# A change to a kernel

A Trainium2 kernel in raw Bass. Each change is traced through the code before it is run; then its result is given, and at the end why.

## The inputs

From the reference program:

~~~python
D_MODEL = 1024
BATCH = 1
SEQ = 256
DEPTH = 2
HEAD_DIM = 64
EPS = 1e-6
A_HEADS = 8
A_PATTERNS = ((128, 1), (512, 4), (2048, 16))
B_Q_HEADS = 8
B_KV_HEADS = 2
B_GROUP = B_Q_HEADS // B_KV_HEADS
B_WINDOW = 128
ATTN_BLOCK = 128
ROPE_THETA = 500000.0
ROT_DIM = HEAD_DIM // 4
C_HEADS = 8
C_KEY_DIM = D_MODEL // C_HEADS
C_VAL_DIM = D_MODEL // C_HEADS
C_CHUNK = 64
D_FF = (7 * D_MODEL) // 2
N_EXPERTS = 8
TOP_K = 2
MOE_BLOCK = 128
N_EVEN = (DEPTH + 1) // 2
N_ODD = DEPTH // 2
A_WIDTH = A_HEADS * HEAD_DIM
B_Q_WIDTH = B_Q_HEADS * HEAD_DIM
B_KV_WIDTH = B_KV_HEADS * HEAD_DIM
IN_ATTN = 3 * A_WIDTH + B_Q_WIDTH + 2 * B_KV_WIDTH
MIX_ATTN = A_WIDTH + B_Q_WIDTH
C_K_WIDTH = C_HEADS * C_KEY_DIM
C_V_WIDTH = C_HEADS * C_VAL_DIM
IN_REC = 2 * C_K_WIDTH + 2 * C_V_WIDTH
kernel_name = "hybrid_dilated_swa_hgrn2_moe"
~~~

The reference program's inputs, by name, type and shape:

~~~text
x: float32 [1, 256, 1024]
positions: int32 [1, 256]
g_mix: float32 [2, 1024]
g_ffn: float32 [2, 1024]
g_final: float32 [1024]
w_in_attn: float32 [1, 1024, 2304]
w_out_attn: float32 [1, 1024, 1024]
attn_sinks: float32 [1, 8]
w_in_rec: float32 [1, 1024, 4096]
rec_lower_bounds: float32 [2, 1024]
rec_norm_g: float32 [1, 1024]
w_out_rec: float32 [1, 1024, 1024]
w_gate_dense: float32 [1, 1024, 3584]
w_up_dense: float32 [1, 1024, 3584]
w_down_dense: float32 [1, 3584, 1024]
w_router: float32 [1, 1024, 8]
w_gate_moe: float32 [1, 8, 1024, 3584]
w_up_moe: float32 [1, 8, 1024, 3584]
w_down_moe: float32 [1, 8, 3584, 1024]
~~~

## The kernel

This version passes the check below. Parts that the changes do not touch are left out, as marked.

~~~python
from contextlib import ExitStack
import numpy as np
import concourse.bass as bass
from concourse import mybir
ALU = mybir.AluOpType
ACT = mybir.ActivationFunctionType
AX = mybir.AxisListType
F32 = mybir.dt.float32
F32R = mybir.dt.float32r
I32 = mybir.dt.int32
U32 = mybir.dt.uint32
U8 = mybir.dt.uint8
P = 128
TT = 2
TOK = P * TT
D = 1024
# ... lines 17 to 19 left out
AH, BH, KVH = 8, 8, 2
# ... lines 21 to 23 left out
CH = 8
# ... lines 25 to 28 left out
BLK = 512
RAW = 7
SPL = 3
FB = FF // BLK
FCH = FF // P
FFN_UNITS = 4 * FB + FCH // 2
LEAD = RAW + SPL
AHEAD = 3
LEVELS = 7
BIG = 3.0e38
# ... lines 39 to 45 stand in the diff
FILLER = {0: (6, 0), 1: (6, 1), 2: (7, 0), 3: (7, 1), 4: (8, 0), 5: (8, 1),
# ... lines 47 to 53 stand in the diff
    def at(self, key, less=0):
        c = self.count.get(key, 0) - less
        p = self.per.get(key, 0)
        return c if self.var is None or not p else self.var * p + c
# ... lines 58 to 67 left out
def spread(ap, dim, n):
    shape = list(ap.shape)
    assert shape[dim] == 1
    shape[dim] = n
    return ap.broadcast_to(shape)
def col_blocks(w, c0, n):
    v = w.rearrange("(k p) f -> p k f", p=P)
    return [v[:, h * 4:h * 4 + 4, c0:c0 + n] for h in range(2)]
def build(nc, x, positions, g_mix, g_ffn, g_final, w_in_attn, w_out_attn, attn_sinks, w_in_rec,
# ... lines 77 to 79 left out
    with ctx:
        def sb(name, shape, dt=F32):
            return ctx.enter_context(nc.sbuf_tensor(name, shape, dt))
        def sem(name):
            return ctx.enter_context(nc.semaphore(name))
# ... lines 85 to 87 left out
        X = sb("X", [P, TT, D])
        U = sb("U", [P, TT, D])
        t_hi = sb("t_hi", [P, KC, TOK], F32R)
        t_lo = sb("t_lo", [P, KC, TOK], F32R)
        h_hi = sb("h_hi", [P, 2, BLK], F32R)
        h_lo = sb("h_lo", [P, 2, BLK], F32R)
        work = sb("work", [P, 13312])
        ident = sb("ident", [P, P])
        tri = sb("tri", [P, P])
        ones = sb("ones", [P, P])
        slots = sb("slots", [P, P])
        iota8 = sb("iota8", [P, 8])
        lev_mask = sb("lev_mask", [P, LEVELS, P], U8)
# ... lines 101 to 103 left out
        posi = sb("posi", [P, TT], I32)
        posf = sb("posf", [P, TT])
        rope = sb("rope", [P, 8, TT, 8])
# ... lines 107 to 113 stand in the diff
        wr_hi, wr_lo = wr16[:, :, 0:NE], wr16[:, :, NE:2 * NE]
        ST = sb("ST", [P, TOK])
        lgT = sb("lgT", [2 * NE, TOK])
# ... lines 117 to 130 left out
        bank = [ctx.enter_context(nc.psum_tensor(f"bank{i}", [P, BLK], F32)) for i in range(8)]
# ... lines 132 to 144 left out
        qT = w_at(0, 2048)
        kT = w_at(2048, 2048)
        fT = w_at(4096, 2048)
        aT = w_at(8192, 2048)
        aX = w_at(10240, 1024)
        V = w_at(11264, 2048).rearrange("p (t n) -> p t n", t=TT)
        sq = w_at(0, 2048).rearrange("p (s n) -> p s n", s=4)
# ... lines 152 to 166 left out
        def proj_place(nb, t, src):
            first = (0, AH, 28, 2 * AH, 2 * AH + BH)[nb]
# ... lines 169 to 178 left out
        unit_done = sem("unit_done")
        full = [sem(f"full{i}") for i in range(8)]
        free = [sem(f"free{i}") for i in range(8)]
# ... lines 182 to 193 left out
        roped = sem("roped")
        mx_ready, ex_ready = sem("mx_ready"), sem("ex_ready")
        p_ready, pv_done, oh_done = sem("p_ready"), sem("pv_done"), sem("oh_done")
# ... lines 197 to 203 stand in the diff
        hh_done = sem("hh_done")
        wr_hi_d, wr_split = sem("wr_hi_d"), sem("wr_split")
        rt_d, rt_e = sem("rt_d"), sem("rt_e")
# ... lines 207 to 215 left out
        stream = []
        for nb in range(4):
            stream += col_blocks(wa, nb * BLK, BLK)
        stream += [wa.rearrange("(k p) f -> p k f", p=P)[:, :, 4 * BLK:4 * BLK + 256]]
        out_a = [col_blocks(w_out_attn[0], nb * BLK, BLK) for nb in range(2)]
        stream += [out_a[nb][h] for h in range(2) for nb in range(2)]
        for b in range(FB):
            stream += col_blocks(w_gate_dense[0], b * BLK, BLK) + col_blocks(w_up_dense[0], b * BLK, BLK)
        down = w_down_dense[0].rearrange("(u k p) n -> p u k n", p=P, k=2)
        stream += [down[:, u] for u in range(FCH // 2)]
        narrow = wrr.rearrange("(k p) f -> p k f", p=P)
        for first in (D, 0):
            stream += [narrow[:, :, first + 256 * j:first + 256 * j + 256] for j in range(4)]
# ... lines 229 to 236 stand in the diff
        FULLS = {GATE + 1: 1, UP + 1: 1, TR: 4, TR + 1: 3}
        ROUND = dict([(f"fill{b}", c) for b, c in FILLS.items()] + [(f"full{b}", c) for b, c in FULLS.items()],
# ... lines 239 to 245 stand in the diff
        def _(sp):
            n = Tally()
            xv = x[0].rearrange("(t p) d -> p t d", p=P)
            sp.dma_start(X[:, 0, :], xv[:, 0, :]).then_inc(x_in, 16)
            sp.dma_start(rows[0:16, :], g_mix.rearrange("l (k p) -> (l k) p", p=P)).then_inc(small_in, 16)
            sp.dma_start(rows[16:32, :], g_ffn.rearrange("l (k p) -> (l k) p", p=P)).then_inc(small_in, 16)
            sp.dma_start(X[:, 1, :], xv[:, 1, :]).then_inc(x_in, 16)
            sp.dma_start(rows[32:40, :], rec_norm_g.rearrange("l (k p) -> (l k) p", p=P)).then_inc(small_in, 16)
            sp.dma_start(rows[40:56, :], rec_lower_bounds.rearrange("l (k p) -> (l k) p", p=P)).then_inc(small_in, 16)
            def load(src, k):
                seen = n.step("unit")
                if k >= RAW:
                    sp.wait_ge(lo_done, n.at("unit", RAW))
# ... lines 259 to 268 left out
            uv = w_up_moe[0].rearrange("e (k p) f -> p e k f", p=P)
# ... lines 270 to 295 left out
        def _(pool):
            pool.memset(ident[:], 0.0).then_inc(pool_seq, 1)
            pool.memset(tri[:], 1.0).then_inc(pool_seq, 1)
            pool.memset(ones[:], 1.0).then_inc(consts, 1)
            pool.memset(epsc[:, 0:1], EPS).then_inc(consts, 1)
            pool.memset(epsc[:, 1:2], float(np.pi / 2)).then_inc(consts, 1)
# ... lines 302 to 315 left out
            pool.wait_ge(unit_done, 20)
# ... lines 317 to 324 left out
            for hf in range(2):
                pool.wait_ge(fg_done, 4 * (hf + 1))
                for lev in range(1, LEVELS):
                    w = 1024 >> (lev - 1)
                    below = tot[lev - 1][:, hf * w:(hf + 1) * w].rearrange("p (n two) -> p n two", two=2)
                    if lev > 1:
# ... lines 331 to 341 stand in the diff
                    pool.tensor_tensor(kv[:, :, 0, :], kv[:, :, 0, :], spread(tv[:, :, 1, :], 2, half),
                                       ALU.mult).then_inc(kr_done, 1)
            pool.wait_ge(rows_set, 1)
            pool.wait_ge(u_done, TT)
            pool.wait_ge(y_stored, 16)
            for t in range(TT):
                for r in range(2):
                    pool.indirect_dma_start(out=sent, out_offset=bass.IndirectOffsetOnAxis(ap=row_to[:, t, r:r + 1], axis=0),
                                            in_=U[:, t, :], in_offset=None).then_inc(rows_sent, 16)
# ... lines 351 to 355 left out
            with pool.Fori(0, before) as i:
                pool.wait_ge(unit_done, i * FFN_UNITS + (U0 + 4 * FB + 1 - FFN_UNITS))
                pool.dma_start(xrow, sent_v[:, bass.ds(i + 1, 1), :]).then_inc(row_block, 16)
                pool.wait_ge(free[YB], i + Y_FREED[0] + 1)
                pool.wait_ge(free[YB + 1], i + Y_FREED[1] + 1)
                pool.dma_start(done_v[:, bass.ds(i, 1), :], ybuf).then_inc(y_stored, 16)
            pool.wait_ge(unit_done, before * FFN_UNITS + (U0 + 4 * FB + 1 - FFN_UNITS))
# ... lines 363 to 372 left out
        def _(act):
            n = Tally()
            def link(ins):
                ins.then_inc(act_seq, 1)
                act.wait_ge(act_seq, n.step("seq"))
            def wait_full(b):
                n.step(f"fill{b}")
                act.wait_ge(full[b], n.step(f"full{b}"))
            def wait_units(k, *banks):
                saw_product(*banks)
                act.wait_ge(unit_done, unit_at(k))
            def unit_at(k):
                return k if n.var is None else n.var * FFN_UNITS + k
            def saw_product(*banks):
                for b in banks:
                    n.step(f"fill{b}")
            def drained(*banks):
                for b in banks:
                    act.wait_ge(free[b], n.at(f"fill{b}"))
            def saw(*banks):
                for b in banks:
                    n.step(f"fill{b}")
                    n.step(f"full{b}")
            def split_to(k):
                while n.count.get("u", 0) < k:
                    u = n.count["u"] = n.count.get("u", 0) + 1
                    n.step("unit")
                    r = (u - 1) % RAW
                    act.wait_ge(loaded[r], n.step(f"loaded{r}", 16))
                    if u > SPL:
                        act.wait_ge(unit_done, n.at("unit", SPL))
                    act.activation(w_hi[:, (u - 1) % SPL, :], raw[:, r, :], ACT.Copy).then_inc(hi_done, 1)
# ... lines 405 to 408 left out
            act.dma_start(wr[:], w_router[0].rearrange("(k p) e -> p k e", p=P)).then_inc(wr_in, 16)
            def rms(k):
                for t in range(TT):
# ... lines 412 to 419 stand in the diff
                    for c in range(2):
                        k = 2 * j + c
                        act.activation(t_hi[:, k, :], bank[TB[j]][:, c * TOK:(c + 1) * TOK], ACT.Copy,
                                       scale=col[:, gain + k:gain + k + 1]).then_inc(th_done, 1)
            saw(4)
            act.wait_ge(consts, 12)
            act.activation(epsc[:, 3:4], epsc[:, 0:1], ACT.Copy)
            act.wait_ge(free[4], 1)
            t_hi_part(0, first=0)
            split_to(SPL)
# ... lines 430 to 435 left out
            act.activation(rope[:, 6, :, :], rope[:, 4, :, :], ACT.Sin, scale=-1.0,
                           bias=epsc[:, 1:2]).then_inc(rope_s, 1)
            act.wait_ge(wr_in, 16)
            act.activation(wr_hi, wr[:], ACT.Copy).then_inc(wr_hi_d, 1)
            def place(nb, b):
                to, src = proj_place(nb, 0, bank[b])
                act.activation(to, src, ACT.Copy, scale=ss[:, 0, 4:5]).then_inc(free[b], 1)
# ... lines 443 to 463 left out
            for s in range(AH + BH + 3):
# ... lines 465 to 480 left out
                if s < AH + BH:
# ... lines 482 to 484 left out
                    act.activation(sc[:, k, 0:P], sc[:, k, 0:P], ACT.Exp, scale=SCALE,
                                   bias=att[:, k, 2:3], accum_out=att[:, k, 4:5]).then_inc(ex_ready, 1)
                    act.activation(sc[:, k, P:3 * P], sc[:, k, P:3 * P], ACT.Exp, scale=SCALE,
                                   bias=att[:, k, 3:4], accum_out=att[:, k, 5:6]).then_inc(ex_ready, 1)
                    if g:
                        act.activation(att[:, k, 8:10], att[:, k, 10:12], ACT.Exp,
                                       scale=SCALE).then_inc(ex_ready, 1)
# ... lines 492 to 495 left out
                if s == 6:
                    wait_units(9, 3)
                    for t in range(TT):
                        to, src = proj_place(4, t, bank[3][:, t * 256:(t + 1) * 256])
                        ins = act.activation(to, src, ACT.Copy, scale=ss[:, 0, 4 + t:5 + t])
                    ins.then_inc(free[3], 1)
                if s in SPLIT_AT:
                    split_to(SPLIT_AT[s])
            def out_proj(base, banks):
                split_to(base + 4)
                saw_product(*banks[0], *banks[1])
            def next_stage(k, gain, base, x_banks):
# ... lines 508 to 511 left out
                drained(*x_banks)
# ... lines 513 to 516 left out
            def ffn_dense(base):
                for b in range(FB):
                    split_to(base + 4 * b + 5)
                    wait_units(base + 4 * b + 2, GATE, GATE + 1)
                    for t in range(TT):
                        act.activation(H[:, t, b * BLK:(b + 1) * BLK], bank[GATE + t][:], ACT.Silu,
                                       scale=ss[:, 1, 4 + t:5 + t]).then_inc(free[GATE + t], 1)
# ... lines 524 to 531 left out
                saw_product(GATE, GATE + 1, YB, YB + 1)
# ... lines 533 to 537 left out
            saw(7)
            for j in range(4):
                split_to(55 + j + 1 + SPL)
                saw_product(j)
                drained(j)
                act.activation(fT[:, j * BLK:(j + 1) * BLK], fT[:, j * BLK:(j + 1) * BLK],
                               ACT.Sigmoid).then_inc(sg_done, 1)
            for j in range(4):
                split_to(59 + j + 1 + SPL)
                saw_product(4 + j)
# ... lines 548 to 577 stand in the diff
            act.dma_start(gf[:], g_final.rearrange("(o n) -> o n", o=1).broadcast_to([P, D])).then_inc(gf_in, 16)
            saw(5, 4, 5)
            act.wait_ge(rt_d, 1)
            act.activation(rt[:, 5, :, 0:1], rt[:, 4, :, 0:1], ACT.Exp).then_inc(rt_e, 1)
            def gather_hi():
                for m, b in enumerate((GATE + 1, UP + 1)):
                    wait_full(b)
                    for c in range(4):
                        k = 4 * m + c
                        act.activation(t_hi[:, k, 0:CAP], bank[b][:, c * P:(c + 1) * P], ACT.Copy,
                                       scale=col[:, 24 + k:25 + k]).then_inc(th_done, 1)
# ... lines 589 to 593 left out
            assert (n.count[f"fill{YB}"], n.count[f"fill{YB + 1}"]) == Y_FREED
            nr = act.value_load(nrounds[0:1, 0:1], min_val=NE, max_val=2 * NE)
            with act.Fori(0, nr) as i:
# ... lines 597 to 614 left out
                act.activation(ybuf[:, 0:BLK], bank[YB][:], ACT.Copy).then_inc(free[YB], 1)
# ... lines 616 to 618 left out
            for t in range(TT):
                saw(*LAST[t])
                drained(*LAST[t])
                link(act.activation(U[:, t, :], X[:, t, :], ACT.Square, accum_out=ss[:, 4, t:t + 1]))
                act.activation(ss[:, 4, 2 + t:3 + t], ss[:, 4, t:t + 1], ACT.Sqrt, scale=1.0 / D,
                               bias=epsc[:, 0:1]).then_inc(sq_done, 1)
        @block.vector
        def _(dve):
            n = Tally()
            def link(ins):
                ins.then_inc(dve_seq, 1)
                dve.wait_ge(dve_seq, n.step("seq"))
            def wait_full(b):
                n.step(f"fill{b}")
                dve.wait_ge(full[b], n.step(f"full{b}"))
            def wait_units(k, *banks):
                saw_product(*banks)
                dve.wait_ge(unit_done, unit_at(k))
            def unit_at(k):
                return k if n.var is None else n.var * FFN_UNITS + k
            def saw_product(*banks):
                for b in banks:
                    n.step(f"fill{b}")
            def drained(*banks):
                for b in banks:
                    dve.wait_ge(free[b], n.at(f"fill{b}"))
            def saw(*banks):
                for b in banks:
                    n.step(f"fill{b}")
                    n.step(f"full{b}")
            def split_to(k):
                while n.count.get("u", 0) < k:
                    u = n.count["u"] = n.count.get("u", 0) + 1
                    dve.wait_ge(hi_done, n.step("unit"))
                    s, r = (u - 1) % SPL, (u - 1) % RAW
                    dve.tensor_tensor(w_lo[:, s, :], raw[:, r, :], w_hi[:, s, :].bitcast(F32),
                                      ALU.subtract).then_inc(lo_done, 1)
            def inverse_rms(k):
# ... lines 657 to 664 stand in the diff
                    dve.wait_ge(th_done, n.step("th", 2))
                    for c in range(2):
                        k = 2 * j + c
                        ins = dve.scalar_tensor_tensor(
                            t_lo[:, k, :], bank[TB[j]][:, c * TOK:(c + 1) * TOK], col[:, gain + k:gain + k + 1],
                            t_hi[:, k, :].bitcast(F32), ALU.mult, ALU.subtract)
                        if c == 1:
                            ins.then_inc(free[TB[j]], 1)
# ... lines 673 to 686 left out
            dve.wait_ge(full[4], 1)
# ... lines 688 to 767 left out
            drained(0, 1, 2, 3)
# ... lines 769 to 780 left out
            for s in range(AH + BH + 3):
# ... lines 782 to 786 left out
                if s < AH + BH:
                    k, g = s % 3, s >= AH
                    if s >= 3:
                        dve.wait_ge(full[PB], n.at(f"full{PB}"))
                    wait_full(SB[s % 2])
                    bias, b = biasB if g else biasA, SB[s % 2]
# ... lines 793 to 795 left out
                    dve.tensor_tensor_reduce(out=sc[:, k, P:3 * P], in0=bank[b][:, P:3 * P], in1=bias[:, P:3 * P],
                                             scale=1.0, scalar=-BIG, op0=ALU.add, op1=ALU.max,
# ... lines 798 to 800 left out
                    drained(b)
# ... lines 802 to 831 left out
                if s == 6:
                    saw_product(3)
                    drained(3, 6, 7)
# ... lines 835 to 837 left out
            def out_proj(base, banks, last):
                split_to(base + 4)
                for nb in range(2):
                    wait_units(base + last[nb] + 1, *banks[nb])
                    for t in range(TT):
                        add_to_x(t, nb, banks[nb][t])
                    if nb == 0:
                        split_to(base + 4 + 2)
# ... lines 846 to 857 left out
            def h_block(b, t, up_bank, gate_bank, rs=None):
                drained(gate_bank)
# ... lines 860 to 897 left out
            drained(7)
# ... lines 899 to 904 left out
            for j in range(4):
# ... lines 906 to 908 left out
                for c in range(2):
                    hd = 2 * j + c
                    fc = fT[:, hd * TOK:(hd + 1) * TOK]
                    link(dve.tensor_scalar(fc, fc, lbc[:, 6, hd:hd + 1], lbc[:, 5, hd:hd + 1], ALU.mult, ALU.add))
                    dve.tensor_scalar(kT[:, hd * TOK:(hd + 1) * TOK], fc, -1.0, 1.0, ALU.mult,
                                      ALU.add).then_inc(fg_done, 1)
            for j in range(4):
                split_to(59 + j + 1 + SPL)
                scale_rows(qT, 59, j, 4 + j)
                dve.wait_ge(sg_done, 4 + j + 1)
                js = slice(j * BLK, (j + 1) * BLK)
                if j == 0:
                    dve.wait_ge(zeroed, 16 * ZEROED)
                    dve.wait_ge(y_stored, 16)
                dve.tensor_tensor(aT[:, js], qT[:, js], kT[:, js], ALU.mult).then_inc(qk_done, 1)
# ... lines 924 to 940 stand in the diff
                half = 1 << i
                qv = qT[:, hf * 1024:(hf + 1) * 1024].rearrange("p (n two h) -> p n two h", two=2, h=half)
                tv = tot[i][:, hf * (1024 >> i):(hf + 1) * (1024 >> i)].rearrange(
                    "p (n two o) -> p n two o", two=2, o=1)
                dve.tensor_tensor(qv[:, :, 1, :], qv[:, :, 1, :], spread(tv[:, :, 0, :], 2, half),
                                  ALU.mult).then_inc(qp_done, 1)
                at = aT[:, hf * 1024:(hf + 1) * 1024].rearrange("p (a n two h) -> p a n two h", a=8, two=2, h=half)
                mk = lev_mask[:, i, :].rearrange("p (a n two h) -> p a n two h", a=1, two=2, h=half)
# ... lines 949 to 993 stand in the diff
            inverse_rms(3)
            R = [rt[:, i] for i in range(12)]
            wait_full(5)
            dve.tensor_copy(R[0], bank[5][:, 0:16].rearrange("p (t e) -> p t e", t=TT)).then_inc(free[5], 1)
            drained(5)
# ... lines 999 to 1017 left out
            for t in range(TT):
                dve.tensor_scalar(U[:, t, :], X[:, t, :], ss[:, 3, 4 + t:5 + t], None, ALU.mult).then_inc(u_done, 1)
# ... lines 1020 to 1023 left out
            drained(4)
# ... lines 1025 to 1028 left out
            dve.reduce_max(cnt[:, 0:1], bank[5][:, 16:24], AX.X).then_inc(free[5], 1)
            drained(5)
# ... lines 1031 to 1059 left out
            def gather_lo():
                for m, b in enumerate((GATE + 1, UP + 1)):
                    wait_full(b)
                    dve.wait_ge(th_done, n.step("th", 4))
                    for c in range(4):
                        k = 4 * m + c
                        ins = dve.scalar_tensor_tensor(
                            t_lo[:, k, 0:CAP], bank[b][:, c * P:(c + 1) * P], col[:, 24 + k:25 + k],
                            t_hi[:, k, 0:CAP].bitcast(F32), ALU.mult, ALU.subtract)
                    ins.then_inc(free[b], 1)
# ... lines 1070 to 1084 left out
            with dve.Fori(0, nr) as i:
# ... lines 1086 to 1102 left out
                dve.tensor_copy(ybuf[:, BLK:D], bank[YB + 1][:]).then_inc(free[YB + 1], 1)
# ... lines 1104 to 1115 left out
            for t in range(TT):
                drained(*LAST[t])
# ... lines 1118 to 1122 left out
        def _(pe):
            n = Tally()
            def open_bank(b):
                last = n.at(f"fill{b}")
                n.step(f"fill{b}")
                if not (isinstance(last, int) and last == 0):
                    pe.wait_ge(free[b], last)
            def drained(*banks):
                for b in banks:
                    pe.wait_ge(free[b], n.at(f"fill{b}"))
            def unit():
                s = n.count.get("u", 0) % SPL
                n.count["u"] = n.count.get("u", 0) + 1
                pe.wait_ge(lo_done, n.step("unit"))
                return s
            def triple(o, lh, ll, rh, rl, start, stop):
# ... lines 1139 to 1146 stand in the diff
                    for c in range(2):
                        for t in range(TT):
                            k = 2 * j + c
                            last = pe.transpose(bank[TB[j]][:, c * TOK + t * P:c * TOK + (t + 1) * P],
                                                rows_of[:, t, k * P:(k + 1) * P], ident[:])
                    last.then_inc(full[TB[j]], 1)
            def cols_block(banks, tiles, n_cols=BLK, units=2, fresh=()):
                for b in banks:
                    open_bank(b)
                for h in range(units):
                    if fresh:
                        drained(*fresh[h * len(fresh) // 2:(h + 1) * len(fresh) // 2])
                    col_unit(banks, tiles, h, units, n_cols)
            def col_unit(banks, tiles, h, units, n_cols=BLK):
                s = unit()
                for t in range(tiles):
                    last = col_half(banks, t, h, units, s, n_cols)
                last.then_inc(unit_done, 1)
            def col_half(banks, t, h, units, s, n_cols=BLK, mixed=False):
                per = KC // units
                for k in range(per):
                    kk = h * per + k
                    wsl = slice(k * n_cols, (k + 1) * n_cols)
                    a_hi, a_lo = t_hi[:, kk, :], t_lo[:, kk, :]
                    if mixed:
                        a_hi, a_lo = outputs_at(t_hi, h_hi, kk), outputs_at(t_lo, h_lo, kk)
                    last = triple(bank[banks[t]][:, 0:n_cols], a_hi[:, t * P:(t + 1) * P],
                                  a_lo[:, t * P:(t + 1) * P], w_hi[:, s, wsl], w_lo[:, s, wsl],
                                  kk == 0, kk == KC - 1)
                return last
# ... lines 1177 to 1179 left out
            pe.transpose(bank[4][:, 0:56], rows[:], ident[0:56, 0:56]).then_inc(full[4], 1)
            pe.wait_ge(x_in, 16 * TT)
            transposes(X)
            def qk_transposes(j):
# ... lines 1184 to 1189 left out
                last.then_inc(full[QKT[j]], 1)
# ... lines 1191 to 1199 left out
            def filler(s):
# ... lines 1201 to 1215 left out
                else:
                    if u == 9 and t == 0:
                        drained(VB[(AH // 2 - 1) % 2])
                    open_bank(OUT_A[u - 9][t])
                    last = col_half(OUT_A[u - 9], t, 0, 2, slot[0], mixed=True)
                if t == 1:
                    last.then_inc(unit_done, 1)
            def scores(h):
# ... lines 1224 to 1227 left out
                if h == 0:
                    drained(*QKT[0:4])
                if h == AH:
                    drained(*QKT[4:7])
# ... lines 1232 to 1235 left out
                pe.matmul(bank[b][:, P:3 * P], qkT[pr, qc, P:TOK], qkT[pr, kc, :], start=True,
                          stop=True).then_inc(full[b], 1)
            slot = [0]
            for s in range(AH + BH + 3):
                if s < AH + BH and s != AH:
                    scores(s)
                if 0 <= s - 3 < AH + BH:
# ... lines 1243 to 1245 left out
                    if h == 0:
                        drained(4, 5)
                    drained(PB)
# ... lines 1249 to 1254 left out
                if 0 <= s - 2 < AH + BH:
# ... lines 1256 to 1261 left out
                    last.then_inc(full[PB], 1)
# ... lines 1263 to 1270 left out
            drained(*VB)
            for nb in range(2):
                col_unit(OUT_A[nb], TT, 1, 2)
            def hidden_transposes(g, tiles):
# ... lines 1275 to 1281 left out
                last.then_inc(full[TR + g % 2], 1)
            def down_units(g, tiles, ybanks, groups):
                drained(TR + g % 2)
                per = 4 // tiles
                for u in range(per // 2):
                    s = unit()
                    for c in range(2):
                        cc = u * 2 + c
                        for t in range(tiles):
                            for m in range(2):
                                hs = slice((cc * tiles + t) * P, (cc * tiles + t + 1) * P)
# ... lines 1293 to 1296 left out
                    last.then_inc(unit_done, 1)
# ... lines 1298 to 1306 left out
            for g in range(14):
                down_units(g, TT, (YB, YB + 1, GATE, GATE + 1), 14)
                if g + 2 < 14:
                    if g + 2 == 12:
                        drained(UP, UP + 1)
                    hidden_transposes(g + 2, TT)
            transposes(X, ((YB, GATE), (YB + 1, GATE + 1)))
            drained(TB[0], TB[1])
            for first in (0, 4):
                for j in range(4):
                    if first == 0 and j == 2:
                        pe.wait_ge(row_done, 2)
                        open_bank(7)
                        pe.matmul(bank[7][:, 0:TOK], ones[:], rs_row[:], start=True, stop=True).then_inc(full[7], 1)
                    open_bank(first + j)
                    s = unit()
                    for c in range(2):
                        for k in range(KC):
                            if first == j == c == 0 and k == KC // 2:
                                drained(TB[2], TB[3])
                            ws = slice(k * 256 + c * P, k * 256 + (c + 1) * P)
                            last = triple(bank[first + j][:, c * TOK:(c + 1) * TOK], w_hi[:, s, ws], w_lo[:, s, ws],
# ... lines 1329 to 1340 stand in the diff
                                         start=True, stop=True)
                else:
                    half = 1 << i
                    for c in range(8):
                        at = hf * 1024 + c * P
                        qv = qT[:, at:at + P].rearrange("p (n two h) -> p n two h", two=2, h=half)
# ... lines 1347 to 1378 stand in the diff
                    for c in range(4):
                        hd = 4 * hf + c
                        o = bank[b][:, c * P:(c + 1) * P]
                        vs = slice(hd * P, (hd + 1) * P)
                        if t == 1:
                            pe.matmul(o, aX[:, vs], V[:, 0, vs], start=True, stop=False)
# ... lines 1385 to 1393 stand in the diff
            for k in range(KC):
                if k % 4 == 0:
                    drained(TB[k // 2], TB[k // 2 + 1])
# ... lines 1397 to 1399 left out
            last.then_inc(full[6], 1)
            drained(6)
            open_bank(5)
# ... lines 1403 to 1405 left out
            last.then_inc(full[5], 1)
            open_bank(4)
# ... lines 1408 to 1411 left out
            pe.matmul(bank[4][:, 8:16], ones[:], m0, start=False, stop=True).then_inc(full[4], 1)
            open_bank(5)
            pe.matmul(bank[5][:, 16:24], ones[:], m0, start=True, stop=False)
            pe.matmul(bank[5][:, 16:24], ones[:], m1, start=False, stop=True).then_inc(full[5], 1)
            def gather():
                pe.wait_ge(s_done, 2)
                pe.wait_ge(u_done, TT)
                for m, b in enumerate((GATE + 1, UP + 1)):
# ... lines 1420 to 1425 left out
                    last.then_inc(full[b], 1)
            def row_transposes():
                pe.wait_ge(row_block, n.step("row", 16))
                for m, b in enumerate((GATE + 1, UP + 1)):
# ... lines 1430 to 1433 left out
                    last.then_inc(full[b], 1)
            def scatter(t, banks):
                for m, b in enumerate(banks):
                    open_bank(b)
                    pe.matmul(bank[b][:], ST[:, t * P:(t + 1) * P], ybuf[:, m * BLK:(m + 1) * BLK],
                              start=True, stop=True).then_inc(full[b], 1)
# ... lines 1440 to 1444 left out
            last.then_inc(full[TR], 1)
            pe.wait_ge(rounds_in, 1)
            nr = pe.value_load(nrounds[0:1, 0:1], min_val=NE, max_val=2 * NE)
            with pe.Fori(0, nr) as i:
# ... lines 1449 to 1458 left out
                for g in range(7):
                    down_units(g, 1, (YB, YB + 1), 7)
                    if g + 2 < 7:
                        if g + 2 == 6:
                            drained(UP)
# ... lines 1464 to 1466 left out
            drained(YB, YB + 1)
# ... lines 1468 to 1488 left out
~~~

## The check

Each version is built for the chip and then run in the instruction-level simulator with its race detector on. The run must end, and the outputs must be finite and agree with the reference within bounds. A version can fail by a data race, a semaphore race, a deadlock, NaN or inf, wrong values, a read of memory that it has not written, or a refusal by the build. The simulator fills memory that was never written with NaN and refuses most reads of bytes that still belong to an earlier tile.

## Change 1, to the kernel above

~~~diff
--- before.py
+++ after.py
@@ -39,7 +39,8 @@
 SCALE = HD ** -0.5
 GATE, UP, TR, YB = 0, 2, 4, 6
 TB = (4, 5, 2, 3)
-OB = (0, 1, 6, 7)
+OWN = (2, 3, 4, 7)
+OB = (5, 6, 4, 7)
 SB, PB, VB = (0, 1), 2, (4, 5)
 QKT = (0, 1, 2, 3, 6, 7, 3)
 OUT_A = ((3, 6), (7, 0))
@@ -47,7 +48,7 @@
           11: (9, 0), 12: (9, 1), 13: (10, 0), 15: (10, 1)}
 SPLIT_AT = {2: 10, 4: 11, 11: 12, 13: 13}
 LAST = ((TR, TR + 1), (GATE, UP))
-OUT_R = ((0, 1), (2, 3))
+OUT_R = ((0, 1), (6, 7))
 class Tally:
     def __init__(self):
         self.count, self.per, self.var = {}, {}, None
@@ -107,7 +108,6 @@
         ss = sb("ss", [P, 5, 8])
         rs_row = sb("rs_row", [P, TOK])
         ss16 = sb("ss16", [P, 3, TT, CH])
-        dg = sb("dg", [P, CH * TT])
         epsc = sb("epsc", [P, 4])
         wr = sb("wr", [P, KC, NE])
         wr16 = sb("wr16", [P, KC, 2 * NE], F32R)
@@ -197,7 +197,7 @@
         fg_done = sem("fg_done")
         qk_done = sem("qk_done")
         tot_done = sem("tot_done")
-        qp_done = sem("qp_done")
+        qp_done, near_done = sem("qp_done"), sem("near_done")
         lev_done = sem("lev_done")
         kr_done = sem("kr_done")
         osq_done, oss_done, ostd_done = sem("osq_done"), sem("oss_done"), sem("ostd_done")
@@ -229,8 +229,8 @@
         for first in (2 * D, 3 * D):
             for nb in range(2):
                 stream += col_blocks(wrr, first + nb * BLK, BLK)
-        for nb in range(2):
-            stream += col_blocks(w_out_rec[0], nb * BLK, BLK)
+        out_r = [col_blocks(w_out_rec[0], nb * BLK, BLK) for nb in range(2)]
+        stream += [out_r[nb][h] for h in range(2) for nb in range(2)]
         U0 = len(stream)
         assert FFN_UNITS % RAW == 0 and FFN_UNITS % SPL == 0
         FILLS = {GATE: 4, GATE + 1: 3 + 1, UP: 4, UP + 1: 3 + 1, TR: 4, TR + 1: 3, YB: 1, YB + 1: 1}
@@ -239,7 +239,7 @@
                      unit=FFN_UNITS)
         def level_bank(i, hf):
             return 4 + (1 + 2 * i + hf) % 4
-        Y_FREED = (11, 11)
+        Y_FREED = (12, 13)
         ZEROED = 2 * NE - 1 + NE + 1
         block = ctx.enter_context(nc.Block())
         @block.sync
@@ -331,11 +331,18 @@
                         pool.wait_ge(tot_done, hf * (LEVELS - 1) + lev - 1)
                     pool.tensor_tensor(tot[lev][:, hf * w // 2:(hf + 1) * w // 2], below[:, :, 0],
                                        below[:, :, 1], ALU.mult).then_inc(tot_done, 1)
+            for j in range(4):
+                pool.wait_ge(qp_done, j + 1)
+                pair = [w[:, j * BLK:(j + 1) * BLK].rearrange("p (n two) -> p n two", two=2) for w in (qT, kT)]
+                pool.tensor_tensor(aX[:, j * 256:(j + 1) * 256], pair[0][:, :, 1], pair[1][:, :, 0],
+                                   ALU.mult).then_inc(near_done, 1)
+            pool.wait_ge(near_done, 4)
             pool.wait_ge(tot_done, 2 * (LEVELS - 1))
             for lev in range(LEVELS):
                 for hf in range(2):
                     half = 1 << lev
-                    pool.wait_ge(lev_done, 2 * lev + hf + 1)
+                    if lev:
+                        pool.wait_ge(lev_done, 2 * lev + hf + 1)
                     kv = kT[:, hf * 1024:(hf + 1) * 1024].rearrange("p (n two h) -> p n two h", two=2, h=half)
                     tv = tot[lev][:, hf * (1024 >> lev):(hf + 1) * (1024 >> lev)].rearrange(
                         "p (n two o) -> p n two o", two=2, o=1)
@@ -412,8 +419,8 @@
                     link(act.activation(U[:, t, :], X[:, t, :], ACT.Square, accum_out=ss[:, k, t:t + 1]))
                 act.activation(ss[:, k, 2:4], ss[:, k, 0:2], ACT.Sqrt, scale=1.0 / D,
                                bias=epsc[:, 0:1]).then_inc(sq_done, 1)
-            def t_hi_part(gain, first=None):
-                for j in range(4):
+            def t_hi_part(gain, first=None, parts=range(4)):
+                for j in parts:
                     if j == 2 and first is not None:
                         split_to(first + 1)
                     wait_full(TB[j])
@@ -548,30 +555,38 @@
                 drained(4 + j)
                 act.activation(qT[:, j * BLK:(j + 1) * BLK], qT[:, j * BLK:(j + 1) * BLK],
                                ACT.Silu).then_inc(sg_done, 1)
-            for nb in range(4):
-                split_to(63 + min(2 * nb + 2, 7) + SPL)
-                wait_units(63 + 2 * nb + 2, 2 * nb % 4, 2 * nb % 4 + 1)
+            def evict(nb):
+                saw_product(2 * nb % 4, 2 * nb % 4 + 1)
+                act.wait_ge(unit_done, 63 + 2 * nb + 2)
                 cs = slice(nb % 2 * BLK, (nb % 2 + 1) * BLK)
                 for t in range(TT):
                     act.activation((V if nb < 2 else U)[:, t, cs], bank[2 * nb % 4 + t][:],
                                    ACT.Copy if nb < 2 else ACT.Silu,
                                    scale=ss[:, 2, 4 + t:5 + t]).then_inc(free[2 * nb % 4 + t], 1)
-            saw(4)
+            def squares(t):
+                for f4 in (2 * t, 2 * t + 1):
+                    wait_full(OB[f4])
+                    act.activation(sq[:, f4, :], bank[OB[f4]][:], ACT.Square).then_inc(osq_done, 1)
+            saw(*OWN)
+            split_to(65 + SPL)
+            evict(0)
+            split_to(67 + SPL)
+            evict(1)
+            split_to(68 + SPL)
             for i in range(LEVELS + 1):
                 saw_product(level_bank(i, 0), level_bank(i, 1))
-            def o_rms(f4):
-                t, hf = f4 // 2, f4 % 2
-                act.wait_ge(oss_done, f4 + 1)
-                act.activation(ss16[:, 1, t, 4 * hf:4 * hf + 4], ss16[:, 0, t, 4 * hf:4 * hf + 4], ACT.Sqrt,
-                               scale=1.0 / P, bias=epsc[:, 0:1]).then_inc(ostd_done, 1)
-            act.activation(epsc[:, 2:3], epsc[:, 0:1], ACT.Sqrt)
-            for f4, b in enumerate(OB):
-                wait_full(b)
-                act.activation(sq[:, f4, :], bank[b][:], ACT.Square).then_inc(osq_done, 1)
-                if f4:
-                    o_rms(f4 - 1)
-            o_rms(3)
-            t_hi_part(32)
+            squares(0)
+            squares(1)
+            split_to(69 + SPL)
+            act.wait_ge(oss_done, 4)
+            act.activation(ss16[:, 1], ss16[:, 0], ACT.Sqrt, scale=1.0 / P, bias=epsc[:, 0:1]).then_inc(ostd_done, 1)
+            evict(2)
+            split_to(70 + SPL)
+            t_hi_part(32, parts=(0, 1))
+            split_to(71 + SPL)
+            evict(3)
+            split_to(72 + SPL)
+            t_hi_part(32, parts=(2, 3))
             out_proj(71, OUT_R)
             next_stage(3, 24, U0, OUT_R[0] + OUT_R[1])
             saw(6)
@@ -657,8 +672,8 @@
                 dve.wait_ge(sq_done, k + 1)
                 dve.reciprocal(ss[:, k, 4:6], ss[:, k, 2:4]).then_inc(rs_done, 1)
                 dve.wait_ge(rs_done, k + 1)
-            def t_lo_part(gain, first=None):
-                for j in range(4):
+            def t_lo_part(gain, first=None, parts=range(4)):
+                for j in parts:
                     if j == 2 and first is not None:
                         split_to(first + 1)
                     wait_full(TB[j])
@@ -924,17 +939,19 @@
                 dve.wait_ge(qk_done, j + 1)
                 dve.wait_ge(fg_done, 2 * (j + 1))
                 dve.tensor_tensor(qT[:, js], qT[:, js], fT[:, js], ALU.mult).then_inc(qp_done, 1)
-            def own():
-                wait_full(4)
-                dve.tensor_copy(dg[:], bank[4][:, 0:CH * TT]).then_inc(free[4], 1)
-                drained(4)
-                link(dve.tensor_tensor(aT[:].rearrange("p (n c) -> p n c", c=P),
-                                       spread(ident[:].rearrange("p (o c) -> p o c", o=1), 1, CH * TT),
-                                       spread(dg[:].rearrange("p (n o) -> p n o", o=1), 2, P), ALU.mult))
+            def own(j):
+                wait_full(OWN[j])
+                dve.tensor_tensor(aT[:, j * BLK:(j + 1) * BLK].rearrange("p (n c) -> p n c", c=P),
+                                  spread(ident[:].rearrange("p (o c) -> p o c", o=1), 1, 4),
+                                  bank[OWN[j]][:].rearrange("p (n c) -> p n c", c=P),
+                                  ALU.mult).then_inc(free[OWN[j]], 1)
             def level(i, hf):
                 lb = level_bank(i, hf)
                 saw_product(lb)
-                dve.wait_ge(lev_done, 2 * i + hf + 1)
+                if i == 0:
+                    dve.wait_ge(near_done, 4)
+                else:
+                    dve.wait_ge(lev_done, 2 * i + hf + 1)
                 if i == LEVELS:
                     dve.tensor_copy(aX[:, hf * BLK:(hf + 1) * BLK], bank[lb][:]).then_inc(free[lb], 1)
                     return
@@ -949,45 +966,51 @@
                 pb = bank[lb][:].rearrange("p (a n h) -> p a n h", a=8, h=half)
                 if i:
                     drained(level_bank(i - 1, hf))
+                else:
+                    dve.wait_ge(lev_done, hf + 1)
+                    drained(*OWN)
                 dve.copy_predicated(at[:, :, :, 1, :], spread(mk[:, :, :, 1, :], 1, 8), pb).then_inc(free[lb], 1)
             dve.wait_ge(tot_done, 2 * (LEVELS - 1))
-            for u in range(8):
-                if u == 7:
-                    level(LEVELS - 1, 0)
-                    level(LEVELS - 1, 1)
-                if u < 7:
-                    split_to(63 + u + 1 + SPL)
-                if u % 2:
-                    saw_product(u // 2 % 2 * 2, u // 2 % 2 * 2 + 1)
-                if u == 1:
-                    own()
-                if u:
-                    for hf in range(2):
-                        level(u - 1 if u < 7 else LEVELS, hf)
-            def o_sums(f4):
-                t, hf = f4 // 2, f4 % 2
-                saw(OB[f4])
-                dve.wait_ge(osq_done, f4 + 1)
-                dve.reduce_sum(ss16[:, 0, t, 4 * hf:4 * hf + 4],
-                               sq[:, f4, :].rearrange("p (h v) -> p h v", h=4), AX.X).then_inc(oss_done, 1)
-            def o_scaled(f4):
-                t, hf = f4 // 2, f4 % 2
-                dve.wait_ge(ostd_done, f4 + 1)
-                hs = slice(4 * hf, 4 * hf + 4)
-                link(dve.reciprocal(ss16[:, 2, t, hs], ss16[:, 1, t, hs]))
-                for c in range(4):
-                    hd = 4 * hf + c
-                    uv = U[:, t, hd * P:(hd + 1) * P]
-                    ins = dve.scalar_tensor_tensor(uv, bank[OB[f4]][:, c * P:(c + 1) * P], ss16[:, 2, t, hd:hd + 1],
-                                                   uv, ALU.mult, ALU.mult)
-                ins.then_inc(free[OB[f4]], 1)
+            for j in range(4):
+                if j == 2:
+                    split_to(63 + SPL)
+                own(j)
+            split_to(64 + SPL)
+            for i in range(LEVELS + 1):
+                for hf in range(2):
+                    level(i, hf)
+                if i in (2, 4, 6, 7):
+                    split_to((65, 66, 67, 68)[i // 2 - 1 if i < 7 else 3] + SPL)
+            def o_sums(t):
+                for f4 in (2 * t, 2 * t + 1):
+                    saw(OB[f4])
+                    dve.wait_ge(osq_done, f4 + 1)
+                    dve.reduce_sum(ss16[:, 0, t, 4 * (f4 % 2):4 * (f4 % 2) + 4],
+                                   sq[:, f4, :].rearrange("p (h v) -> p h v", h=4), AX.X).then_inc(oss_done, 1)
+            def o_scaled(hf):
+                drained(2 * hf, 2 * hf + 1)
+                for t in range(TT):
+                    f4 = 2 * t + hf
+                    for c in range(4):
+                        hd = 4 * hf + c
+                        uv = U[:, t, hd * P:(hd + 1) * P]
+                        ins = dve.scalar_tensor_tensor(uv, bank[OB[f4]][:, c * P:(c + 1) * P],
+                                                       ss16[:, 2, t, hd:hd + 1], uv, ALU.mult, ALU.mult)
+                    ins.then_inc(free[OB[f4]], 1)
+            saw_product(0, 1, 2, 3, 0, 1, 2, 3)
             o_sums(0)
-            for f4 in range(4):
-                if f4 < 3:
-                    o_sums(f4 + 1)
-                o_scaled(f4)
-            t_lo_part(32)
-            out_proj(71, OUT_R, (1, 3))
+            o_sums(1)
+            split_to(69 + SPL)
+            dve.wait_ge(ostd_done, 1)
+            link(dve.reciprocal(ss16[:, 2], ss16[:, 1]))
+            o_scaled(0)
+            split_to(70 + SPL)
+            t_lo_part(32, parts=(0, 1))
+            split_to(71 + SPL)
+            o_scaled(1)
+            split_to(72 + SPL)
+            t_lo_part(32, parts=(2, 3))
+            out_proj(71, OUT_R, (2, 3))
             t_lo_part(24)
             wait_full(6)
             dve.tensor_copy(lgT[:], bank[6][0:2 * NE, 0:TOK]).then_inc(free[6], 1)
@@ -1139,8 +1162,8 @@
                 pe.matmul(o, lh, rh, start=start, stop=False)
                 pe.matmul(o, lh, rl, start=False, stop=False)
                 return pe.matmul(o, ll, rh, start=False, stop=stop)
-            def transposes(rows_of, halves=((), ())):
-                for j in range(4):
+            def transposes(rows_of, halves=((), ()), parts=range(4)):
+                for j in parts:
                     if j % 2 == 0:
                         drained(*halves[j // 2])
                     open_bank(TB[j])
@@ -1329,12 +1352,16 @@
                                           t_hi[:, k, :], t_lo[:, k, :], k == 0, k == KC - 1)
                     last.then_inc(unit_done, 1)
             def level(i, hf):
-                pe.wait_ge(qp_done, 4 + (2 * (i - 1) + hf + 1 if i else 0))
                 if i:
+                    pe.wait_ge(qp_done, 4 + 2 * (i - 1) + hf + 1)
                     pe.wait_ge(kr_done, 2 * (i - 1) + hf + 1)
+                else:
+                    pe.wait_ge(near_done, 2 * hf + 2)
                 lb = level_bank(i, hf)
                 open_bank(lb)
-                if i == LEVELS:
+                if i == 0:
+                    last = pe.matmul(bank[lb][:], ones[:], aX[:, hf * BLK:(hf + 1) * BLK], start=True, stop=True)
+                elif i == LEVELS:
                     for c in range(4):
                         at = (4 * hf + c) * TOK
                         last = pe.matmul(bank[lb][:, c * P:(c + 1) * P], kT[:, at:at + P], qT[:, at + P:at + TOK],
@@ -1347,32 +1374,18 @@
                         last = pe.matmul(bank[lb][:, c * P // 2:(c + 1) * P // 2].rearrange("p (n h) -> p n h", h=half),
                                          kT[:, at:at + P], qv[:, :, 1, :], start=True, stop=True)
                 last.then_inc(lev_done, 1)
-            def own_products():
-                pe.wait_ge(qk_done, 4)
-                open_bank(4)
-                for c in range(CH * TT):
-                    last = pe.matmul(bank[4][:, c:c + 1], aT[:, c * P:(c + 1) * P], ones[:, 0:1],
-                                     start=True, stop=True)
-                last.then_inc(full[4], 1)
-            for nb in range(4):
-                ba = 2 * nb % 4
-                open_bank(ba)
-                open_bank(ba + 1)
-                for h in range(2):
-                    u = 2 * nb + h
-                    s = unit()
-                    col_half([ba, ba + 1], 0, h, 2, s)
-                    if u == 7:
-                        level(LEVELS - 1, 0)
-                        level(LEVELS - 1, 1)
-                    col_half([ba, ba + 1], 1, h, 2, s).then_inc(unit_done, 1)
-                    if u == 1:
-                        own_products()
-                    if u:
-                        for hf in range(2):
-                            level(u - 1 if u < 7 else LEVELS, hf)
-            for t in range(TT):
+            def own_products(j):
+                pe.wait_ge(qk_done, j + 1)
+                open_bank(OWN[j])
+                pe.matmul(bank[OWN[j]][:], ones[:], aT[:, j * BLK:(j + 1) * BLK], start=True,
+                          stop=True).then_inc(full[OWN[j]], 1)
+            def level_pair(i):
+                for hf in range(2):
+                    level(i, hf)
+            def outputs(t):
                 drained(*(level_bank(LEVELS - 1 + t, hf) for hf in range(2)))
+                if t == 0:
+                    drained(2, 3)
                 for hf in range(2):
                     b = OB[2 * t + hf]
                     open_bank(b)
@@ -1385,9 +1398,45 @@
                         last = pe.matmul(o, aT[:, hd * TOK + t * P:hd * TOK + (t + 1) * P], V[:, t, vs],
                                          start=t == 0, stop=True)
                     last.then_inc(full[b], 1)
-            transposes(U, ((OB[0], OB[2]), (OB[1], OB[3])))
+            own_products(0)
+            own_products(1)
+            for u in range(8):
+                ba = u // 2 * 2 % 4
+                if u % 2 == 0:
+                    open_bank(ba)
+                    open_bank(ba + 1)
+                s = unit()
+                col_half([ba, ba + 1], 0, u % 2, 2, s)
+                if u == 0:
+                    own_products(2)
+                elif u < 4:
+                    level_pair(2 * u - 1)
+                elif u == 4:
+                    level_pair(LEVELS)
+                elif u == 5:
+                    outputs(1)
+                elif u == 7:
+                    transposes(U, ((OB[0], OB[2]), ()), parts=(0, 1))
+                col_half([ba, ba + 1], 1, u % 2, 2, s).then_inc(unit_done, 1)
+                if u == 0:
+                    own_products(3)
+                    level_pair(0)
+                elif u < 4:
+                    level_pair(2 * u)
+                elif u == 4:
+                    outputs(0)
+            drained(TB[0], TB[1])
             for nb in range(2):
-                cols_block([2 * nb, 2 * nb + 1], TT, fresh=TB if nb == 0 else ())
+                for b in OUT_R[nb]:
+                    open_bank(b)
+                s = unit()
+                col_half(OUT_R[nb], 0, 0, 2, s)
+                if nb == 1:
+                    transposes(U, ((), (OB[1], OB[3])), parts=(2, 3))
+                col_half(OUT_R[nb], 1, 0, 2, s).then_inc(unit_done, 1)
+            drained(TB[2], TB[3])
+            for nb in range(2):
+                col_unit(OUT_R[nb], TT, 1, 2)
             transposes(X, OUT_R)
             pe.wait_ge(wr_split, 1)
             open_bank(6)
~~~

### Trace

1. Hunks in order.
- `OWN = (2, 3, 4, 7)` is new; `OB` becomes (5, 6, 4, 7) and `OUT_R` becomes ((0, 1), (6, 7)).
- `dg` goes; semaphore `near_done` comes.
- The `w_out_rec` stream is reordered to half-major.
- `Y_FREED` becomes (12, 13).
- Pool: four pair products go into `aX`, and the `lev_done` wait is dropped for level 0.
- ACT: `parts` on `t_hi_part`; `evict`, `squares`, one Sqrt over all of `ss16`, new split targets.
- DVE: `own(j)` reads PSUM directly, level 0 waits change, and `o_sums`, `o_scaled` and the splits are regrouped.
- PE: `transposes` gets `parts`, level 0 uses `ones`, and units 64 to 73 are interleaved with levels, outputs and transposes.

2. Stream order. Units 72 to 75 become (nb 0, h 0), (nb 1, h 0), (nb 0, h 1), (nb 1, h 1). PE runs a `col_half` pair with h = 0 for nb 0 and 1, then `col_unit(OUT_R[nb], TT, 1, 2)`, the same order. DVE's `out_proj(71, OUT_R, (2, 3))` waits for unit 74 and unit 75. These agree.

3. Own products. PE multiplies `ones` with `aT[:, j * BLK:(j + 1) * BLK]`, giving column sums on every row, and `ident` keeps the diagonal. DVE overwrites `aT` in place after `wait_full(OWN[j])`, so PE's read is over. There is one PSUM input and 512 fp32 columns, which is one bank. Legal.

4. Level 0. Does `aX` hold what the strided matmul gave? Column n is qT[2n+1]·kT[2n]; the `ones` matmul sums over partitions onto every row, and the mask picks the row. Pool waits `qp_done, j + 1`, so qT already carries fT. Pool rewrites kT only after `near_done, 4`, and DVE rewrites qT only after `near_done, 4`. PE's `near_done, 2 * hf + 2` covers 512 columns per half. DVE reaches the predicated copy after `lev_done, hf + 1` and `drained(*OWN)`, which orders it behind its own writes to `aT`. Later, DVE refills `aX` at level 7 after lev_done 15 and 16, long after PE's level 0 read. Whether other work arrays overlap `aX` depends on left-out lines; the first Pool write is at least behind DVE's `y_stored` and `zeroed` waits.

5. Level banks. Level 0 uses 5 and 6; level 1 uses 7 and 4 and waits through `open_bank` for `own(3)` and `own(2)`; level 6 uses 5 and 6; level 7 uses 7 and 4. `outputs(0)` writes 5 and 6 after level 6 is drained; `outputs(1)` writes 4 and 7 after level 7 is drained. `drained(2, 3)` at t = 0 waits for `evict(1)`, and ACT's in-order queue puts `evict(0)` before it, so V is whole.

6. Can the splits lock up? ACT's split of unit u waits for unit u−3.
- First trip: unit 64 needs lo 64, already split in the earlier loop to 66. DVE's `split_to(64 + SPL)` = 67 needs unit 64, whose `col_half` comes before level 0.
- Middle: u = 4 is unit 68. lo 68 comes after DVE level 2, which PE issued at the end of u = 1, and hi 68 needs unit 65, finished then.
- u = 7 is unit 71: lo 71 follows level 7, and hi 71 needs unit 68.
No cycle through here.

7. Does `t_hi_part(32, parts=(0, 1))` overwrite operands still in use? It writes k = 0..3 after the transposes inside u = 7. Unit 70 (h = 0) used kk 0..3 and precedes those transposes on PE, where the Trainium skill's TensorE page says matmuls start and complete in program order. The second half of unit 71 reads kk 4..7. Disjoint.

8. Transposes inside u = 7. `halves` is ((5, 4), ()). `drained(5, 4)` covers the fills of `outputs`; `o_scaled(0)` frees 5 (f4 = 0) and 4 (f4 = 2). It needs `ostd_done, 1`, then `drained(0, 1)`, which is `evict(2)` after unit 69. PE has completed unit 69 by then. The two banks are opened for transposes only after the drain, so this wait is met.

9. Transposes inside nb = 1 of the final loop. Here the order differs. The lines are `for b in OUT_R[nb]: open_bank(b)`, then `col_half(OUT_R[nb], 0, 0, 2, s)`, then `transposes(U, ((), (OB[1], OB[3])), parts=(2, 3))`. With nb = 1, `OUT_R[1]` = (6, 7). `OB[1]` = 6 and `OB[3]` = 7. They are the same two banks.

Suspicion: does the drain count the fill just opened? `open_bank` does `last = n.at(f"fill{b}")`, then `n.step(f"fill{b}")`, and waits for `last`. `drained` waits `free[b]` ≥ `n.at(f"fill{b}")`, now `last + 1`. In `transposes`, j = 2 gives `drained(*halves[1])`, which is `drained(6, 7)`.

Numbers: the absolute totals can be worked back from `Y_FREED` = (12, 13), which counts the frees of banks 6 and 7 before the expert rounds. In relative terms, let the output fill in bank 6 be fill F. `o_scaled(1)` brings free[6] to F. `open_bank(6)` makes the count F + 1 and waits for F, which is met. `drained(6)` then waits for F + 1.

10. Who raises free[6] to F + 1? The body of `add_to_x` is left out, but the only reader of the product in bank 6 is `out_proj` on DVE, which for nb = 1 follows `wait_units(71 + 3 + 1, ...)`, unit 75. Unit 75 is issued by PE after this wait. DVE is also stuck earlier: after `split_to(72 + SPL)`, `t_lo_part(32, parts=(2, 3))` needs full[2], which these same transposes would raise. ACT's hi 75 needs unit 72 (finished), then `t_hi_part(32, parts=(2, 3))` waits for full[2] too. No other engine frees 6.

Could spare frees exist? `Y_FREED` moves by +1 for bank 6 (OUT_R) and +2 for bank 7 (OWN, OUT_R); Pool waits `i + Y_FREED[0] + 1` as an exact count of frees, so the tally is one free per fill with no slack. `Tally.at` with no loop variable returns the count itself. The wait is never met.

11. The remaining places. `drained(TB[0], TB[1])` before the loop is met by `t_lo_part` parts 0 and 1. Unit 73's lo comes from `split_to(70 + SPL)`. `o_scaled(1)` waits `drained(2, 3)`, met by `evict(3)` after unit 71. So every engine does reach the point of step 9.

12. Weighing. Semaphore, bank and operand order earlier look sound, so the run should get as far as unit 73's second half. There PE waits on frees of banks 6 and 7 that only its own later units allow. It holds on every schedule, so a hang is the forecast.

Verdict before the run: it deadlocks (chance of passing: 4 in 100).

### Result

The version deadlocked.

~~~text
DeadlockException: Deadlock detected!
simulate(): machine quiescent with 9 timeline(s) still parked — deadlock:
  Core 0: PE waits for ACT, ACT waits for PE.
  The program has branches, so an instruction said to be still to come may never run.
  Core 0: PE is stuck at I-5912 (EventSemaphore, just before kernel.py:1173): free6 (Sem131) is 10 and must be >= 11. ACT I-1778 (Activation, kernel.py:630) would add 1, but comes 169 instructions after I-1417, where ACT is stuck; 2 more instructions would add to it.
  Core 0: ACT is stuck at I-1417 (Activation, kernel.py:429): full2 (Sem119) is 21 and must be >= 22. PE I-5916 (Matmult, kernel.py:1173) would add 1, but comes 4 instructions after I-5912, where PE is stuck; 2 more instructions would add to it.
  Core 0: SP is stuck at I-216 (DMACopy, kernel.py:265): lo_done (Sem115) is 75 and must be >= 76. DVE I-2725 (TensorTensor, kernel.py:669) would add 1, but comes 8 instructions after I-2714, where DVE is stuck; 44 more instructions would add to it.
  Core 0: DVE is stuck at I-2714 (EventSemaphore, just before kernel.py:683): full2 (Sem119) is 21 and must be >= 22. PE I-5916 (Matmult, kernel.py:1173) would add 1, but comes 4 instructions after I-5912, where PE is stuck; 2 more instructions would add to it.
  Core 0: PL is stuck at I-797 (EventSemaphore, just before kernel.py:356): rows
~~~

## Trying a fix

Steps 9 and 10 found this: free6 is 10, PE wants 11, and full2 is 21 where ACT and DVE want 22. The opens of banks 6 and 7 already wait for `o_scaled(1)`, so the repair is to drop the second, self-counting drain. The other printed drains precede their opens.

~~~diff
--- before.py
+++ after.py
@@ -1433,5 +1433,5 @@
                 col_half(OUT_R[nb], 0, 0, 2, s)
                 if nb == 1:
-                    transposes(U, ((), (OB[1], OB[3])), parts=(2, 3))
+                    transposes(U, parts=(2, 3))
                 col_half(OUT_R[nb], 1, 0, 2, s).then_inc(unit_done, 1)
             drained(TB[2], TB[3])
~~~

PE already waits for the output fills of banks 6 and 7 in `open_bank`, so both token tiles of `U` are scaled before the transposes. Banks 2 and 3 still wait for `evict(3)` through their own opens. Units 74 and 75 need splits that depend only on units 71 and 72. The risk is a later fault that the hang hid, in `next_stage` or in `Y_FREED`; the printed counts agree, so a pass is likelier. Chance of passing: 85 in 100.

The patched version passed the check.

The run confirms the repair: without the second drain PE gets past the wait, and no fault shows behind it. The patch cures the fault and gives up neither order nor overlap; it was not run on a chip.

"The other printed drains precede their opens" is false: PE's `drained(6)` comes after bank 6's fill, harmlessly behind `last.then_inc(full[6], 1)`. Nor do the splits "depend only on units 71 and 72": DVE's `split_to(72 + SPL)` also follows `o_scaled(1)`.

## Why change 1 failed

The rule comes from the code: `open_bank` steps `fill{b}` and waits for the old value, while `drained` waits for the current one, so a drain asks for the free of every fill already opened.

Before the change `transposes` drained the output banks before any new fill of them was opened, so the tally still ended at the outputs' own fills.

A chip would hang too (not run): these are semaphore waits in PE's own stream, and the Trainium skill's page on debugging hangs names unsatisfiable semaphore waits as a cause.

The trace in hindsight. Step 9 decided it, and its relative count holds with F = 10.

Step 10 says "No other engine frees 6"; ACT does, in `act.activation(ybuf[:, 0:BLK], bank[YB][:], ACT.Copy).then_inc(free[YB], 1)`. The finding stands, since that instruction lies far beyond ACT's own stall.

Step 10 rested on the left-out `add_to_x`, and step 4 on left-out overlaps of the work arrays. The result settles that PE reaches this wait with no earlier stop; the patched version, which differs only in this call, settles that the rest passes the check.

To carry over. When a block that waits for banks to drain is moved between opening those banks and the end of their fill, recount the wait: a drain that uses the running tally now asks for the free of the fill just opened.
